# Startup of the first feed-forward block: when the left operand of its second step is fetched, and how its mixed sums are issued

A Trainium2 kernel in Tile, reviewed for correctness before it was run.

## The reference

~~~python
import math
import jax, jax.numpy as jnp
from jax import lax
import numpy as np
D_MODEL = 1024
BATCH = 1
SEQ = 1024
DEPTH = 1
D_MIX = D_MODEL
ATT_WIDTH = D_MIX // 2
SSD_WIDTH = D_MIX - ATT_WIDTH
HEAD_DIM = 64
N_Q_HEADS = ATT_WIDTH // HEAD_DIM
N_KV_HEADS = 2
Q_PER_KV = N_Q_HEADS // N_KV_HEADS
ROPE_AXIS_DIM = HEAD_DIM // 2
ROPE_THETA = 10000.0
Q_BLOCK = 128
GRID_W = 64
SSD_HEAD_DIM = 64
SSD_HEADS = SSD_WIDTH // SSD_HEAD_DIM
SSD_GROUPS = 2
HEADS_PER_GROUP = SSD_HEADS // SSD_GROUPS
D_STATE = 128
CONV_WIDTH = 5
CONV_CH = SSD_WIDTH + 2 * SSD_GROUPS * D_STATE
CHUNK = 128
N_DIRS = 2
D_FF = 2816
PLE_DIM = 256
N_NORMS = 4
ALPHA = (2.0 * DEPTH) ** 0.25
BETA = (8.0 * DEPTH) ** -0.25
SPLIT_SIZES = [N_Q_HEADS * HEAD_DIM, N_KV_HEADS * HEAD_DIM, N_KV_HEADS * HEAD_DIM,
               SSD_WIDTH, SSD_WIDTH, SSD_GROUPS * D_STATE, SSD_GROUPS * D_STATE,
               N_DIRS * SSD_HEADS]
IN_PROJ_WIDTH = sum(SPLIT_SIZES)
SPLIT_POINTS = [int(v) for v in np.cumsum(SPLIT_SIZES)[:-1]]
LN_EPS = 1e-5
RMS_EPS = 1e-6
kernel_name = "hymba_attn_ssd_macaron_deepnorm_block"
def _layer_norm(x, g, b):
    xf = x.astype(jnp.float32)
    mu = jnp.mean(xf, axis=-1, keepdims=True)
    var = jnp.mean(jnp.square(xf - mu), axis=-1, keepdims=True)
    y = (xf - mu) * lax.rsqrt(var + LN_EPS) * g.astype(jnp.float32) + b.astype(jnp.float32)
    return y.astype(x.dtype)
def _rms(xf, w):
    return xf * lax.rsqrt(jnp.mean(jnp.square(xf), axis=-1, keepdims=True) + RMS_EPS) * w.astype(jnp.float32)
def _swiglu(x, w_in, w_out):
    gate, up = jnp.split(x @ w_in, 2, axis=-1)
    return (jax.nn.silu(gate) * up) @ w_out
def _axial_rope_tables(S):
    rows = S // GRID_W
    row = jnp.repeat(jnp.arange(rows, dtype=jnp.float32), GRID_W)
    col = jnp.tile(jnp.arange(GRID_W, dtype=jnp.float32), rows)
    inv = ROPE_THETA ** (-jnp.arange(0, ROPE_AXIS_DIM, 2, dtype=jnp.float32) / ROPE_AXIS_DIM)
    ang = jnp.concatenate([row[:, None] * inv, col[:, None] * inv], axis=-1)
    return jnp.cos(ang), jnp.sin(ang)
def _apply_rope(xf, cos, sin):
    xr = xf.reshape(*xf.shape[:-1], HEAD_DIM // 2, 2)
    x0, x1 = xr[..., 0], xr[..., 1]
    c = cos[None, :, None, :]
    s = sin[None, :, None, :]
    return jnp.stack([x0 * c - x1 * s, x0 * s + x1 * c], axis=-1).reshape(xf.shape)
def _block_attention(q, k, v):
    B, S = q.shape[0], q.shape[1]
    nblk = S // Q_BLOCK
    scale = HEAD_DIM ** -0.5
    qb = q.reshape(B, nblk, Q_BLOCK, N_KV_HEADS, Q_PER_KV, HEAD_DIM).transpose(1, 0, 2, 3, 4, 5)
    def one_block(qi):
        s = jnp.einsum('bqhgd,bkhd->bhgqk', qi, k, preferred_element_type=jnp.float32) * scale
        pr = jax.nn.softmax(s, axis=-1)
        return jnp.einsum('bhgqk,bkhd->bqhgd', pr.astype(v.dtype), v)
    out = lax.map(one_block, qb)
    return out.transpose(1, 0, 2, 3, 4, 5).reshape(B, S, N_Q_HEADS * HEAD_DIM)
def _ssd_scan(xh, dt, a, bm, cm):
    B, S = xh.shape[0], xh.shape[1]
    nc = S // CHUNK
    G, R, P, N = SSD_GROUPS, HEADS_PER_GROUP, SSD_HEAD_DIM, D_STATE
    xd = (xh * dt[..., None]).reshape(B, nc, CHUNK, G, R, P)
    adt = (dt * a).reshape(B, nc, CHUNK, G, R).transpose(0, 3, 4, 1, 2)
    a_cum = jnp.cumsum(adt, axis=-1)
    b_c = bm.reshape(B, nc, CHUNK, G, N)
    c_c = cm.reshape(B, nc, CHUNK, G, N)
    tril = jnp.tril(jnp.ones((CHUNK, CHUNK), dtype=bool))
    seg = a_cum[..., :, None] - a_cum[..., None, :]
    Lmat = jnp.exp(jnp.where(tril, seg, -jnp.inf))
    cb = jnp.einsum('bclgn,bcsgn->bcgls', c_c, b_c)
    y_diag = jnp.einsum('bcgls,bgrcls,bcsgrp->bclgrp', cb, Lmat, xd)
    decay_states = jnp.exp(a_cum[..., -1:] - a_cum)
    states = jnp.einsum('bcsgn,bgrcs,bcsgrp->bcgrpn', b_c, decay_states, xd)
    chunk_decay = jnp.exp(a_cum[..., -1])
    def step(h, inp):
        st, d = inp
        return h * d[..., None, None] + st, h
    h0 = jnp.zeros((B, G, R, P, N), jnp.float32)
    _, prev = lax.scan(step, h0, (jnp.moveaxis(states, 1, 0), jnp.moveaxis(chunk_decay, 3, 0)))
    prev = jnp.moveaxis(prev, 0, 1)
    y_off = jnp.einsum('bclgn,bcgrpn,bgrcl->bclgrp', c_c, prev, jnp.exp(a_cum))
    return (y_diag + y_off).reshape(B, S, G, R, P)
def setup_inputs(seed: int = 0) -> dict:
    key = jax.random.key(seed)
    ks = jax.random.split(key, 21)
    L = DEPTH
    nrm = jax.random.normal
    x = nrm(ks[0], (BATCH, SEQ, D_MODEL), jnp.float32)
    p = nrm(ks[1], (DEPTH, BATCH, SEQ, PLE_DIM), jnp.float32)
    ln_g = 1.0 + 0.02 * nrm(ks[2], (L, N_NORMS, D_MODEL), jnp.float32)
    ln_b = 0.02 * nrm(ks[3], (L, N_NORMS, D_MODEL), jnp.float32)
    ffn1_w_in = nrm(ks[4], (L, D_MODEL, 2 * D_FF), jnp.float32) * D_MODEL ** -0.5
    ffn1_w_out = nrm(ks[5], (L, D_FF, D_MODEL), jnp.float32) * (D_FF ** -0.5 * BETA)
    w_in = nrm(ks[6], (L, D_MODEL, IN_PROJ_WIDTH), jnp.float32) * D_MODEL ** -0.5
    q_norm = 1.0 + 0.02 * nrm(ks[7], (L, HEAD_DIM), jnp.float32)
    k_norm = 1.0 + 0.02 * nrm(ks[8], (L, HEAD_DIM), jnp.float32)
    conv_w = nrm(ks[9], (L, CONV_WIDTH, CONV_CH), jnp.float32) * CONV_WIDTH ** -0.5
    conv_b = 0.02 * nrm(ks[10], (L, CONV_CH), jnp.float32)
    dt0 = jnp.exp(jax.random.uniform(ks[11], (L, N_DIRS, SSD_HEADS), jnp.float32,
                                     minval=math.log(1e-3), maxval=math.log(1e-1)))
    dt_bias = dt0 + jnp.log(-jnp.expm1(-dt0))
    a_log = jnp.log(jax.random.uniform(ks[12], (L, N_DIRS, SSD_HEADS), jnp.float32, minval=1.0, maxval=16.0))
    d_skip = 1.0 + 0.1 * nrm(ks[13], (L, SSD_HEADS), jnp.float32)
    ssd_norm = 1.0 + 0.02 * nrm(ks[14], (L, SSD_WIDTH), jnp.float32)
    w_out = nrm(ks[15], (L, D_MIX, D_MODEL), jnp.float32) * (D_MIX ** -0.5 * BETA)
    ffn2_w_in = nrm(ks[16], (L, D_MODEL, 2 * D_FF), jnp.float32) * D_MODEL ** -0.5
    ffn2_w_out = nrm(ks[17], (L, D_FF, D_MODEL), jnp.float32) * (D_FF ** -0.5 * BETA)
    ple_w = nrm(ks[18], (L, PLE_DIM, D_MODEL), jnp.float32) * (PLE_DIM ** -0.5 * BETA)
    ple_gate_w = nrm(ks[19], (L, D_MODEL, D_MODEL), jnp.float32) * D_MODEL ** -0.5
    ple_gate_b = 0.02 * nrm(ks[20], (L, D_MODEL), jnp.float32)
    return {"x": x, "p": p, "ln_g": ln_g, "ln_b": ln_b,
            "ffn1_w_in": ffn1_w_in, "ffn1_w_out": ffn1_w_out,
            "w_in": w_in, "q_norm": q_norm, "k_norm": k_norm,
            "conv_w": conv_w, "conv_b": conv_b, "dt_bias": dt_bias, "a_log": a_log,
            "d_skip": d_skip, "ssd_norm": ssd_norm, "w_out": w_out,
            "ffn2_w_in": ffn2_w_in, "ffn2_w_out": ffn2_w_out,
            "ple_w": ple_w, "ple_gate_w": ple_gate_w, "ple_gate_b": ple_gate_b}
def reference(x, p, ln_g, ln_b, ffn1_w_in, ffn1_w_out, w_in, q_norm, k_norm,
              conv_w, conv_b, dt_bias, a_log, d_skip, ssd_norm, w_out,
              ffn2_w_in, ffn2_w_out, ple_w, ple_gate_w, ple_gate_b):
    B, S, _ = x.shape
    cos, sin = _axial_rope_tables(S)
    G, R, P = SSD_GROUPS, HEADS_PER_GROUP, SSD_HEAD_DIM
    for i in range(DEPTH):
        x = _layer_norm(ALPHA * x + 0.5 * _swiglu(x, ffn1_w_in[i], ffn1_w_out[i]), ln_g[i, 0], ln_b[i, 0])
        u = x @ w_in[i]
        q, k, v, z, xs, bm, cm, dt_raw = jnp.split(u, SPLIT_POINTS, axis=-1)
        qf = _rms(q.reshape(B, S, N_Q_HEADS, HEAD_DIM).astype(jnp.float32), q_norm[i])
        kf = _rms(k.reshape(B, S, N_KV_HEADS, HEAD_DIM).astype(jnp.float32), k_norm[i])
        qh = _apply_rope(qf, cos, sin).astype(x.dtype)
        kh = _apply_rope(kf, cos, sin).astype(x.dtype)
        vh = v.reshape(B, S, N_KV_HEADS, HEAD_DIM)
        att_out = _block_attention(qh, kh, vh)
        xbc = jnp.concatenate([xs, bm, cm], axis=-1)
        cw = conv_w[i].astype(xbc.dtype).reshape(CONV_WIDTH, 1, CONV_CH)
        xbc = lax.conv_general_dilated(xbc, cw, window_strides=(1,),
                                       padding=[(CONV_WIDTH // 2, CONV_WIDTH // 2)],
                                       dimension_numbers=('NWC', 'WIO', 'NWC'),
                                       feature_group_count=CONV_CH)
        xbc = jax.nn.silu(xbc.astype(jnp.float32) + conv_b[i].astype(jnp.float32))
        xs_c, bm_c, cm_c = jnp.split(xbc, [SSD_WIDTH, SSD_WIDTH + G * D_STATE], axis=-1)
        xh = xs_c.reshape(B, S, G, R, P)
        bm_c = bm_c.reshape(B, S, G, D_STATE)
        cm_c = cm_c.reshape(B, S, G, D_STATE)
        dt_all = jax.nn.softplus(dt_raw.astype(jnp.float32).reshape(B, S, N_DIRS, G, R)
                                 + dt_bias[i].astype(jnp.float32).reshape(N_DIRS, G, R))
        a_all = -jnp.exp(a_log[i].astype(jnp.float32)).reshape(N_DIRS, G, R)
        y_f = _ssd_scan(xh, dt_all[:, :, 0], a_all[0], bm_c, cm_c)
        y_b = jnp.flip(_ssd_scan(jnp.flip(xh, 1), jnp.flip(dt_all[:, :, 1], 1), a_all[1],
                                 jnp.flip(bm_c, 1), jnp.flip(cm_c, 1)), 1)
        y = y_f + y_b + d_skip[i].astype(jnp.float32).reshape(G, R)[:, :, None] * xh
        y = y.reshape(B, S, SSD_WIDTH) * jax.nn.silu(z.astype(jnp.float32))
        y = _rms(y.reshape(B, S, G, SSD_WIDTH // G), jnp.ones((), jnp.float32)).reshape(B, S, SSD_WIDTH)
        ssd_out = (y * ssd_norm[i].astype(jnp.float32)).astype(x.dtype)
        mix = jnp.concatenate([att_out, ssd_out], axis=-1) @ w_out[i]
        x = _layer_norm(ALPHA * x + mix, ln_g[i, 1], ln_b[i, 1])
        x = _layer_norm(ALPHA * x + 0.5 * _swiglu(x, ffn2_w_in[i], ffn2_w_out[i]), ln_g[i, 2], ln_b[i, 2])
        e = p[i] @ ple_w[i]
        gate = jax.nn.sigmoid(x @ ple_gate_w[i] + ple_gate_b[i])
        x = _layer_norm(ALPHA * x + gate * e, ln_g[i, 3], ln_b[i, 3])
    return x
_drawn_inputs = setup_inputs
def setup_inputs(seed=0):
    import zlib
    import numpy as np
    out = dict(_drawn_inputs(seed))
    spreads = {}
    factors = {'q_norm': 26.806,
     'k_norm': 27.905,
     'conv_b': 5.873,
     'd_skip': 6.392,
     'ssd_norm': 26.29,
     'ple_gate_b': 28.977}
    for name, (base, spread) in spreads.items():
        noise = np.random.default_rng([zlib.crc32(name.encode()), seed]).standard_normal(out[name].shape)
        drawn = base * np.exp(spread * noise) if base else spread * noise
        out[name] = __import__('jax').numpy.asarray(drawn.astype(out[name].dtype))
    for name, factor in factors.items():
        out[name] = (out[name] * factor).astype(out[name].dtype)
    return out
~~~

## The kernel before

This version deadlocked:

~~~text
DeadlockException: Deadlock detected!
Tile raw_180 (needed by I-181, InstDMACopy from kernel.py::76) is waiting for a slot of tag 'raw' (without tag= or offset=, a tile's tag is its name) of pool 'rawp' (bufs=5); all of that tag's slots are held by raw_151, raw_153, raw_155, raw_157, raw_159.
Tile xh10_400 (needed by I-448, InstTensorCopy from kernel.py::188) is waiting for a slot of tag 'xh10' (without tag= or offset=, a tile's tag is its name) of pool 'xp' (bufs=1); all of that tag's slots are held by xh10_130.
If the tiles on a line above must be live at the same time, raise bufs= for their tag or give some of them another tag.
  line 1618, in kernel: with tile.TileContext(nc, schedule_with_timeline_sim=True) as tc:
~~~

Parts that the change does not touch are left out, as marked.

~~~python
import math
from contextlib import ExitStack, contextmanager
import numpy as np
import concourse.bass as bass
import concourse.tile as tile
from concourse import mybir
F32 = mybir.dt.float32
F32R = mybir.dt.float32r
BF16 = mybir.dt.bfloat16
AF = mybir.ActivationFunctionType
ALU = mybir.AluOpType
AX = mybir.AxisListType
PSUM = bass.MemoryType.PSUM
DRAM = bass.MemoryType.DRAM
P = 128
S = 1024
D = 1024
NT = S // P
KD = D // P
DFF = 2816
NF = DFF // P
NP = NF // 2
HD = 64
NQ = 8
NKV = 2
SSDH = 8
ALPHA = 2.0 ** 0.25
LN_EPS = 1e-5
RMS_EPS = 1e-6
NEG = -1e30
class Layer:
    def __init__(self, ctx, tc, I, out):
        self.ctx, self.tc, self.nc, self.I, self.out = ctx, tc, tc.nc, I, out
        self.const = ctx.enter_context(tc.tile_pool(name="const", bufs=1))
        self.big = ctx.enter_context(tc.tile_pool(name="big", bufs=2, space=PSUM))
        self.sm = ctx.enter_context(tc.tile_pool(name="sm", bufs=4, space=PSUM))
        self.dram = ctx.enter_context(tc.tile_pool(name="dram", bufs=1, space=DRAM))
        self.small = ctx.enter_context(tc.tile_pool(name="small", bufs=4))
        self.ring = ctx.enter_context(tc.tile_pool(name="ring", bufs=10))
        self.xp = ctx.enter_context(tc.tile_pool(name="xp", bufs=1))
        nc = self.nc
        self.ident = self.const.tile([P, P], F32, name="ident")
        self.mhalf = self.const.tile([P, 16], F32, name="mhalf")
        nc.gpsimd.memset(self.mhalf, -0.5)
        self.pend = []
    def psb(self):
        return self.big.tile([P, 1024], F32, name="big")
    def pss(self):
        return self.sm.tile([P, 512], F32, name="sm")
    @contextmanager
    def in_order(self, *engines):
# ... lines 52 to 59 left out
        for i in traced[start:]:
            if i.engine in engines:
                if i.engine in before:
                    self.tc.add_manual_dep(i, before[i.engine].name, dep, reason="in_order")
# ... lines 64 to 71 left out
    def open_raw(self, ctx, n):
        self.rp = ctx.enter_context(self.tc.tile_pool(name="rawp", bufs=n, side="right"))
    def raw(self, src, n=1024):
        r = self.rp.tile([P, 1024], F32, name="raw")
        self.nc.sync.dma_start(out=r[:, :n], in_=src)
        return r
    def split(self, src, n=512, pool=None, eng=None):
        return self.split_into((pool or self.ring).tile([P, 2, 512], F32R, name="blk"), src, n, eng)
    def split_later(self, src):
        b = self.ring.tile([P, 2, 512], F32R, name="blk")
# ... lines 82 to 87 left out
    def wload(self, src, pool=None):
        r = self.raw(src)
        return [self.split(r[:, i * 512:(i + 1) * 512], pool=pool) for i in range(2)]
    def mm3(self, ps, pairs):
        n = 3 * len(pairs)
# ... lines 93 to 97 left out
    def newton(self, r, v, n):
        V = self.nc.vector
        t = self.small.tile([P, 16], F32, name="rs_t")[:, :n]
# ... lines 101 to 107 left out
    def unit(self, h, u):
        return [self.xp.tile([P, 4, 512], F32R, name=f"x{'hl'[j]}{h}{u}") for j in range(2)]
# ... lines 110 to 114 left out
    def load_ln(self, i, pool, names=("ln_g", "ln_b")):
        nc = self.nc
        g, b = (pool.tile([P, D], F32, name=n) for n in names)
# ... lines 118 to 120 left out
    def ln_stats(self, a, size=512):
        nc = self.nc
        n = D // size
        st = self.small.tile([P, 4, 6], F32, name="ln_st")[:, :n]
# ... lines 125 to 129 left out
    def ln_rest(self, st, a):
        k = self.small.tile([P, 8], F32, name="ln_k")
# ... lines 132 to 145 left out
    def ln_factors(self, k):
        V = self.nc.vector
# ... lines 148 to 151 left out
    def ln_apply(self, a, k, gb, n=1):
        V = self.nc.vector
# ... lines 154 to 194 left out
    def mixed_sums(self, g, u, tmp, G):
        left, steps = self.mixed_steps(g, u, tmp, G)
        for do in steps:
            do()
        return left
    def mixed_steps(self, g, u, tmp, G):
        a11, a12, a21, a22 = g[:, :512], g[:, 512:], u[:, :512], u[:, 512:]
        s1, s2, s3, s4 = (tmp.tile([P, 512], F32, name=f"s{i + 1}") for i in range(4))
# ... lines 203 to 207 left out
    def gate_blocks(self, g):
        return [self.split(g[:, i * 512:(i + 1) * 512]) for i in range(2)]
    def ffn_first(self, X, tmp, sg, g):
        w = self.gate_blocks(g)
# ... lines 212 to 219 left out
    def right_sums(self, c, i, wo):
        nc, V = self.nc, self.nc.vector
        pool = c.enter_context(self.tc.tile_pool(name=f"wsum{i}", bufs=1))
        to = [self.dram.tile([4, P, 512], F32, name=f"wT{i}_{q}") for q in range(NP)]
# ... lines 224 to 229 left out
        def load(q):
            w1, w2 = (pool.tile([P, D], F32, name=n) for n in ("wr1", "wr2"))
            nc.sync.dma_start(out=w1, in_=wo[2 * q])
            nc.sync.dma_start(out=w2, in_=wo[2 * q + 1])
            return w1, w2, pool.tile([P, 512], F32, name="wt2")
        def sums(q, w1, w2, t):
            V.tensor_tensor(out=w1[:, lo], in0=w1[:, hi], in1=w1[:, lo], op=ALU.subtract)
            V.tensor_tensor(out=t, in0=w2[:, hi], in1=w1[:, lo], op=ALU.subtract)
# ... lines 238 to 242 left out
        def step(n):
            q = n // 2
            if n % 2:
                return sums(q, *tiles[q])
            with self.behind(mybir.EngineType.SP):
                store()
# ... lines 249 to 251 left out
    def left_factors(self, i, tmp):
        nc, V = self.nc, self.nc.vector
        hS = [self.dram.tile([7, P, 512], F32, name=f"hS{i}_{j}") for j in range(NP)]
        lo, hi = slice(0, 512), slice(512, 1024)
        even = []
        def store(f, h):
            def put(k, src):
                nc.sync.dma_start(out=hS[f // 2][k], in_=src)
            def combine(name, a, b, op=ALU.subtract):
                t = tmp.tile([P, 512], F32, name=name)
# ... lines 262 to 277 left out
    def ffn_rest(self, X, tmp, to, blocks, p1, sg, between=(), G=None):
        between = list(between)
        nc = self.nc
        V, G, A = nc.vector, G or nc.gpsimd, nc.scalar
        b2, b1, b3, b22, b4 = blocks
        u2, u3, p5 = (tmp.tile([P, 512], F32, name=name) for name in ("u2", "u3", "p5"))
        V.tensor_tensor(out=u2, in0=p1, in1=self.product(b2, X["T2"]), op=ALU.add)
        if between:
            between.pop(0)()
# ... lines 287 to 291 left out
        G.tensor_tensor(out=p5, in0=u3, in1=p5, op=ALU.add)
        V.tensor_tensor(out=u3, in0=u3, in1=self.product(b22, X["T4"]), op=ALU.add)
        V.tensor_tensor(out=sg[:, 512:], in0=u2, in1=self.product(b4, X["B22"]), op=ALU.add)
        A.activation(out=sg, in_=sg, func=AF.Silu)
# ... lines 296 to 298 left out
    def ffn_h(self, X, wi, tmp, store, pre=(), done=0, aside=None, raws=(), mixed=None, G1=None):
        nc = self.nc
        def first(f):
            g, u = raws if f == done and raws else (self.raw(wi[f, 0]), self.raw(wi[f, 1]))
            p1, sg = pre[f] if f < len(pre) else self.ffn_first(X, tmp, tmp.tile([P, S], F32, name="sg"), g)
            return (g, u, tmp), p1, sg
        prev = None
        for f in range(done, NF + 1):
            s = first(f) if f < NF else None
            self.pop(2)
            if prev:
                left = mixed if f == done + 1 and mixed else self.mixed_sums(*prev[0], self.nc.gpsimd)
                self.ffn_rest(X, tmp, lambda h: store(f - 1, h), [b() if callable(b) else self.split(b) for b in left], *prev[1:], G=nc.vector if f == NF else G1 if f == done + 1 else None)
            for _ in range(0 if f < 4 or not aside else 2 if f % 4 == 0 and f > 4 else 1):
                aside.pop(0)()
            prev = s
    def slot(self):
        names = [f"x{j}{h}{u}" for h in range(2) for u in range(2) for j in "hl"]
        self.slots = (self.slots + 1) % 8
        return self.xp.tile([P, 4, 512], F32R, name=names[self.slots])
    def ring_raw(self, src):
        r = self.ring.tile([P, 1024], F32, name="blk")
        self.nc.sync.dma_start(out=r, in_=src)
        return r
    def ffn_strassen(self, c, hS, wo, wT, acc, load, affine, hooks, last):
        nc = self.nc
        V, A = nc.vector, nc.scalar
        mp = c.enter_context(self.tc.tile_pool(name="macc", bufs=1))
        scale = 0.5 / ALPHA
        lo, hi = slice(0, 512), slice(512, 1024)
        C = {"11": (0, lo), "12": (0, hi), "21": (4, lo), "22": (4, hi)}
        M = {}
# ... lines 331 to 333 left out
        def fetch(n):
            (k, right, _), j = products[n // NP], n % NP
            raws[n] = self.ring.tile([P, 2, 512], F32, name="blk")
            nc.sync.dma_start(out=raws[n][:, 0], in_=hS[j][k])
            nc.sync.dma_start(out=raws[n][:, 1], in_=right(j))
        def split(n):
            r = raws.pop(n)
            b = parts[n] = self.slot().rearrange("p (b l) c -> p b l c", l=2)
# ... lines 342 to 368 left out
        for p, (_, _, to) in enumerate(products):
            if p == 0 or p == 3:
                i = 1 if p == 0 else 5
                M[i] = [mp.tile([P, 512], F32, name=f"M{i}{q}") for q in range(4)]
# ... lines 373 to 375 left out
            for j in range(NP):
# ... lines 377 to 379 left out
                while made < min(n + 6, NP * len(products)):
                    split(made)
                    made += 1
                if (p, j) in loads:
                    behind(loads[p, j])
                for work in hooks.get((p, j), ()):
                    work()
                b = parts.pop(n)
                for q in range(4):
# ... lines 389 to 402 left out
    def ffn_y(self, c, i, x, hS, wo, wT, weights, after=None, xln=None):
        tc = self.tc
        other = c.enter_context(tc.tile_pool(name=f"other{i}", bufs=8))
        tp = c.enter_context(tc.tile_pool(name=f"ysum{i}", bufs=1))
        pools = [c.enter_context(tc.tile_pool(name=f"acc{i}{side}", bufs=1, side=side)) for side in ("right", "left")]
        acc = [pools[t // 4].tile([P, D], F32, name=f"acc{i}_{t}") for t in range(NT)]
# ... lines 409 to 411 left out
        def affine(t0, m):
            if xln is None:
                return
            V = self.nc.vector
# ... lines 416 to 420 left out
        def in_other(src):
            r = self.ring_raw(src)
            blocks.extend(self.split(r[:, k * 512:(k + 1) * 512], pool=other) for k in range(2))
        lnp = []
        new = []
# ... lines 426 to 443 left out
        def tables():
            with self.behind(mybir.EngineType.SP):
                lnp.extend(self.load_ln(i, tp, ("s1", "s2")))
        hooks[1, 7] = [tables]
        for t in range(4):
# ... lines 449 to 455 left out
        with ExitStack() as c2:
            if xln is not None:
                xgb = self.load_ln(xln, c2.enter_context(tc.tile_pool(name="xgb", bufs=1, side="right")))
            self.ffn_strassen(c2, hS, wo, wT, acc, load, affine, hooks, last)
        self.rp = c.enter_context(tc.tile_pool(name=f"rawy{i}", bufs=2))
        return acc, new, blocks, tp, turn
    def begin(self, pool, tmp, spare):
        nc, I = self.nc, self.I
        V, A = nc.vector, nc.scalar
        self.eD = self.dram.tile([NT, P, D], F32, name="eD")
        a = slice(0, 512)
        first = [pool.tile([P, 4, 512], F32, name=f"xET4{j}") for j in "hl"]
        first = [t[:, k] for t in first for k in range(4)]
        todo = []
        kept = [where.tile([P, 4, 512], F32, name=name) for where, name in ((self.xp, "xh10"), (self.xp, "xl10"), (pool, "xET3h"), (self.xp, "xl11"))]
        def loaded(src):
            r, b = first.pop(0), self.ring.tile([P, 2, 512], F32R, name="blk")
# ... lines 473 to 483 left out
        pT, we = [[], []], [[], []]
        def load_p(h, k):
            pT[h].append(loaded(I["pT"][:, k, h * 512:(h + 1) * 512]))
        def load_e(n, k):
            we[n].append(loaded(I["we"][n][:, k * 512:(k + 1) * 512]))
        for k in range(2):
            load_p(0, k)
            load_e(0, k)
        for load in (load_e, load_p):
            for k in range(2):
                load(1, k)
        nc.sync.dma_start(out=self.ident, in_=I["ident"])
        raws = []
        for k in range(4):
            for src in (I["xT"][:, k], I["xT"][:, k + 4]):
                i = len(raws)
                if i < 7:
                    r = self.rp.tile([P, D], F32, name="raw") if i < 5 else spare.tile([P, D], F32, name=f"wr{i - 4}")
                    nc.sync.dma_start(out=r, in_=src)
                    raws.append((r[:, :512], r[:, 512:]))
                else:
                    raws.append([tmp.tile([P, 512], F32, name=n) for n in ("h1", "h2")])
                    for j, r in enumerate(raws[-1]):
                        nc.sync.dma_start(out=r, in_=src[:, j * 512:(j + 1) * 512])
        sg = [tmp.tile([P, S], F32, name="sg") for f in range(3)]
        gu = self.xp.tile([P, 4, 512], F32, name="xh11").rearrange("p (a b) c -> p a (b c)", b=2)
        for dst, f, j in ((sg[0], 0, 0), (sg[1], 1, 0), (gu[:, 0], 0, 0), (gu[:, 1], 0, 1), (sg[2], 2, 0)):
            nc.sync.dma_start(out=dst, in_=I["wi1"][f, j])
        u1 = tmp.tile([P, S], F32, name="sg")
        nc.sync.dma_start(out=u1, in_=I["wi1"][1, 1])
        g1 = self.raw(I["wi1"][1, 0])
        (r11, r12), (r21, r22) = ([[r[j] for r in raws[i::2]] for j in range(2)] for i in range(2))
        s = [tmp.tile([P, 512], F32, name=f"s{k + 1}") for k in range(4)]
        for b, r in todo:
            self.split_into(b, r)
        X = dict(B11=self.unit(0, 0), B21=self.unit(0, 1))
        def rest(n):
            return [pool.tile([P, 4, 512], F32R, name=f"xE{n}{j}") for j in "hl"]
        X["T2"] = rest("T2")
        def put(name, k, src):
            return lambda: self.put(X, name, k, a, src)
        def less(out, x, y):
            return lambda: V.tensor_tensor(out=out, in0=x, in1=y, op=ALU.subtract)
        w = {}
        def left(f, i):
            def do():
                w[f, i] = self.split(sg[f][:, i * 512:(i + 1) * 512])
            return do
        def sum1(k):
            return [less(r11[k], r12[k], r11[k]), less(s[k], r22[k], r11[k])]
        def staggered(first, then):
            return first(0) + sum((first(k + 1) + then(k) for k in range(3)), []) + then(3)
        def b11(k):
            return [put("B11", k, r11[k])]
        def b21(k):
            return [put("B21", k, r21[k])]
        def t2(k):
            return [put("T2", k, s[k])]
        def sum4(k):
            return [less(r21[k], r21[k], s[k])]
        beside = [[], b11(0) + b21(0), [], b11(1) + b21(1) + sum1(0), [], b11(2) + b21(2) + sum1(1), b11(3) + b21(3) + sum1(2), sum1(3),
                  t2(0) + sum4(0), t2(1) + sum4(1), t2(2) + sum4(2), t2(3) + sum4(3), [left(0, 0), left(0, 1)], [left(1, 0), left(1, 1)], [], []]
        units = [(t, n) for u in range(2) for n in range(2) for t in range(u * 4, u * 4 + 4)]
        for i, ((t, n), work) in enumerate(zip(units, beside)):
            ple_unit(i, t, n)
            for do in work:
                do()
        work = []
        X["T1"], X["T3"], X["T4"] = self.unit(1, 0), rest("T3"), rest("T4")
        a11, a12, a21, a22 = (gu[:, i, j * 512:(j + 1) * 512] for i in range(2) for j in range(2))
        m = [tmp.tile([P, 512], F32, name=f"s{k + 1}") for k in range(4)]
        blocks0 = []
        def block(src):
            return lambda: blocks0.append(self.split(src))
        work += [lambda: V.tensor_tensor(out=m[0], in0=a21, in1=a22, op=ALU.add), less(m[1], m[0], a11), block(m[1]), block(m[0])]
        work += [put("T1", k, r11[k]) for k in range(4)] + [left(2, 0), left(2, 1), less(m[2], a11, a21)]
        work += staggered(lambda k: [less(r12[k], r22[k], r12[k])], lambda k: [put("T3", k, r12[k])])
        work += [block(m[2]), less(m[3], a12, m[1])]
        work += [put("T4", k, r21[k]) for k in range(4)]
        work += [block(a22), block(m[3])]
        X["B22"] = None
        def b22(k):
            def do():
                X["B22"] = X["B22"] or self.unit(1, 1)
                self.put(X, "B22", k, a, r22[k])
            return do
        left1, sums1 = self.mixed_steps(g1, u1, tmp, V)
        blocks1 = list(left1)
        def block1():
            b = self.split(left1[0])
            blocks1[0] = lambda: b
        work += sums1[:2] + [b22(k) for k in range(4)] + [block1] + sums1[2:]
        pre = []
        for f, n in enumerate((5, 6, 7)):
            p1 = sg[f][:, 512:]
            p = [self.product(w[f, i], X[b]) for i, b in enumerate(("B11", "B21"))]
            for _ in range(n):
                work.pop(0)()
            A.copy(out=p1, in_=p[0])
            V.tensor_tensor(out=sg[f][:, :512], in0=p1, in1=p[1], op=ALU.add)
            pre.append((p1, sg[f]))
        for do in work:
            do()
        return X, pre, blocks0, (g1, u1), blocks1
    def in_proj(self, c, xT):
        nc, tc, I = self.nc, self.tc, self.I
        vpool = c.enter_context(tc.tile_pool(name="qkv", bufs=1))
        V = vpool.tile([P, NT, NKV, 2, HD], F32R, name="V")
        pool = c.enter_context(tc.tile_pool(name="qk", bufs=1))
        K = pool.tile([P, NKV, 2, S], F32R, name="K")
        Q = pool.tile([P, NQ, S], F32R, name="Q")
        self.qkv = (Q, K, V)
        self.dt = self.decays.tile([P, NT, 16], F32, name="dt")
        with ExitStack() as c2:
            self.qkv_part(c2, xT)
        with ExitStack() as c2:
            self.xn_pool, wk = (c2.enter_context(tc.tile_pool(name=n, bufs=2)) for n in ("xturn", "xwork"))
            prep = self.ssd_prep(c2.enter_context(tc.tile_pool(name="prep", bufs=1)))
            self.xbc_part(c2, wk, xT, prep)
    def bcast(self, pool, name, key, n):
        t = pool.tile([P, n], F32, name=name)
        self.nc.sync.dma_start(out=t, in_=self.I[key].broadcast_to([P, n]))
        return t
    def kv_weights(self, part):
        if part == 0:
            self.wkv = []
        for k in ((0,), (3, 6))[part]:
            n = min(3, KD - k)
            r = self.raw(self.I["wkv"][:, k * 272:(k + n) * 272], n * 272)
            self.wkv += [self.split(r[:, i * 272:(i + 1) * 272], 272) for i in range(n)]
    def kv(self, t, xT):
        ps = self.pss()
        prs = []
        for k, x in enumerate(self.tok(xT, t)):
# ... lines 618 to 631 left out
    def qkv_part(self, c, xT):
        nc, tc, I = self.nc, self.tc, self.I
        Q, K, V = self.qkv
        tabs = c.enter_context(tc.tile_pool(name="tabs", bufs=1))
        wk = c.enter_context(tc.tile_pool(name="qwork", bufs=2))
        cs = tabs.tile([P, NT, HD], F32, name="cs")
        sn = tabs.tile([P, NT, HD], F32, name="sn")
# ... lines 639 to 641 left out
        T = {}
        def tables(nm, scale):
            w = self.bcast(tabs, f"w_{nm}", f"{nm}n", HD)
            ws = self.bcast(tabs, f"ws_{nm}", f"{nm}ns", HD)
            T1 = tabs.tile([P, NT, HD], F32, name="T1")
            T2 = tabs.tile([P, NT, HD], F32, name="T2")
# ... lines 648 to 650 left out
        def norm(ps, nh):
            v = ps.rearrange("p (h d) -> p h d", d=HD)
            sq = wk.tile([P, nh, HD], F32, name="sq")
            nc.scalar.activation(out=sq, in_=v, func=AF.Square)
            ss = self.small.tile([P, 16], F32, name="ss")[:, :nh]
            nc.vector.reduce_sum(ss, sq, axis=AX.X)
            nc.vector.tensor_scalar(out=ss, in0=ss, scalar1=1.0 / HD, scalar2=RMS_EPS, op0=ALU.mult, op1=ALU.add)
            r = self.small.tile([P, 16], F32, name="qr")[:, :nh]
            nc.gpsimd.tensor_tensor(out=r, in0=ss, in1=self.mhalf[:, :nh], op=ALU.pow)
            return v, nh, sq, ss, r
        def rope(v, nh, m, ss, r, nm, t):
            self.newton(r, ss, nh)
            qn = wk.tile([P, nh, HD], F32, name="qn")
# ... lines 664 to 673 left out
        NK = NKV * HD
# ... lines 675 to 682 left out
        def kv_back(t, st):
            kn = rope(*st, "k", t).unsqueeze(2).broadcast_to([P, NKV, 2, HD])
            kd = wk.tile([P, NKV, 2, 2, HD], F32R, name="qs", bufs=4)
# ... lines 686 to 696 left out
        def q_back(t, st):
            qs = wk.tile([P, NQ, 2, HD], F32R, name="qs", bufs=4)
# ... lines 699 to 745 left out
    def xbc_part(self, c, wk, xT, prep):
        nc, tc, I = self.nc, self.tc, self.I
        zwk = c.enter_context(tc.tile_pool(name="zwork2", bufs=1))
        tabs = c.enter_context(tc.tile_pool(name="xtab", bufs=1))
        cw = tabs.tile([P, 8, 6], F32, name="cw")
        nc.sync.dma_start(out=cw, in_=I["cw"])
        self.xbn = self.dram.tile([NT, P, 768], F32, name="xbn")
        self.bcT = self.dram.tile([P, 4, S], F32, name="bcT")
# ... lines 754 to 762 left out
        for j in range(8):
            a = wk.tile([P, S], F32, name="conv", bufs=3)
# ... lines 765 to 785 left out
            if j < 6:
                xn = self.xn_pool.tile([P, NT, P], F32, name="xn_t")
# ... lines 788 to 801 left out
    def z_tile(self, t, ps, wk):
        z = wk.tile([P, 512], F32, name="z")
        self.nc.scalar.activation(out=z, in_=ps, func=AF.Silu)
        self.nc.sync.dma_start(out=self.zd[t], in_=z)
    def z_part(self, c, xT, turn, between):
        wk = c.enter_context(self.tc.tile_pool(name="zwork", bufs=2))
        self.zd = self.dram.tile([NT, P, 512], F32, name="zd")
# ... lines 809 to 813 left out
    def z_last(self, xT, aside):
        nc, V = self.nc, self.nc.vector
        ps = self.z_product(NT - 1, xT)
        r = self.ring.tile([P, 1024], F32, name="blk")
# ... lines 818 to 828 left out
    def ssd_prep(self, wk):
        nc, tc, I = self.nc, self.tc, self.I
        V = nc.vector
        N16 = NT * 16
        def tmp(nm, dt=F32):
            return wk.tile([P, N16], dt, name=nm)
# ... lines 835 to 849 left out
        A = self.bcast(wk, "pa", "a_log", 16)
        nc.scalar.activation(out=A, in_=A, func=AF.Exp)
        ldt = wk.tile([P, 2, NT, 8], F32, name="ldt")
# ... lines 853 to 855 left out
        adt = wk.tile([P, 2, NT, 8], F32, name="adt")
        for d in range(2):
            V.scalar_tensor_tensor(out=adt[:, d], in0=self.dt[:, :, d * 8:d * 8 + 8], scalar=-1.0, in1=A[:, d * 8:d * 8 + 8].unsqueeze(1).broadcast_to([P, NT, 8]), op0=ALU.mult, op1=ALU.mult)
        tri = wk.tile([P, 3, P], F32, name="tri")
# ... lines 860 to 865 left out
        self.Fn = wk.tile([P, NT, 16], F32, name="Fn")
# ... lines 867 to 869 left out
        self.eF = const.tile([P, NT, 16], F32, name="eF")
        nc.scalar.activation(out=self.eF, in_=self.Fn, func=AF.Exp)
        self.cd = const.tile([P, NT, 16], F32, name="cd")
        self.sdt = const.tile([P, NT, 16], F32, name="sdt")
# ... lines 874 to 880 left out
        self.sc = [self.dram.tile([2, 3, NT, 8, P], BF16, name=f"sc{i}") for i in range(2)]
# ... lines 882 to 886 left out
        FT = [wk.tile([64, 2, P], F32, name=f"FT{i}") for i in range(2)]
        nc.scalar.copy(out=FT[0], in_=pr[0:64, 0:256].rearrange("p (d l) -> p d l", d=2))
        V.tensor_tensor(out=FT[1], in0=FT[0], in1=pl[0:64, 0:256].rearrange("p (d l) -> p d l", d=2), op=ALU.subtract)
        for w in range(2):
            parts = wk.tile([64, 3, 2, P], BF16, name="Fparts")
# ... lines 892 to 897 left out
    def attention(self, c, mixT, aside, begin):
        nc, tc = self.nc, self.tc
        Q, K, V = self.qkv
        pp = c.enter_context(tc.tile_pool(name="prob", bufs=2))
        ev = c.enter_context(tc.tile_pool(name="attev", bufs=1))
        pt_pool = c.enter_context(tc.tile_pool(name="ptp", bufs=1))
        units = [(qh, hp, hh) for qh in range(2) for hp in range(NQ // 2) for hh in range(2)]
        st = {}
        def scores(i):
            qh, hp, hh = units[i // 4]
            qt, h = i % 4, hp * 2 + hh
            if qt == 0:
                if hh == 0:
                    st[qh, hp] = dict(
                        raw=ev.tile([P, 512], F32, name="a_raw", bufs=2),
                        rsum=self.small.tile([P, 2, 4], F32, name="rsum"))
                st[qh, hp, hh] = [[p.tile([P, 4, 512], F32R, name=n) for n in names] for p, names in (
# ... lines 915 to 922 left out
        def softmax(i, ps):
            qh, hp, hh = units[i // 4]
            qt = i % 4
            nm = self.small.tile([P, 1], F32, name="nm")
            nc.vector.tensor_reduce(out=nm, in_=ps, axis=AX.X, op=ALU.max, negate=True)
            pr = pp.tile([P, S], F32, name="pr")
# ... lines 929 to 945 left out
        def values(u, part):
# ... lines 947 to 958 left out
            del st[qh, hp, hh]
            raw, rsum = st[qh, hp]["raw"], st[qh, hp]["rsum"]
            tmp = ev.tile([64, 512], F32, name="a_tmp")
            nc.scalar.copy(out=tmp, in_=po[64:128])
            nc.vector.tensor_tensor(out=raw[hh * 64:(hh + 1) * 64], in0=po[0:64], in1=tmp, op=ALU.add)
            if hh:
                rinv = self.small.tile([P, 2, 4], F32, name="rinv")
                nc.vector.reciprocal(rinv, rsum)
                rx = ev.tile([P, 4, 2, 64], F32, name="rx")
                nc.gpsimd.tensor_copy(rx, rinv.rearrange("p h q -> p q h").unsqueeze(3).broadcast_to([P, 4, 2, 64]))
                st["norm"] = (qh, hp, rx, raw)
        def normalise():
            if "norm" not in st:
                return
            qh, hp, rx, raw = st.pop("norm")
            R = self.pss()
            for qt in range(4):
                nc.tensor.matmul(R[:, qt * P:(qt + 1) * P], lhsT=rx[:, qt].rearrange("p h d -> p (h d)"), rhs=self.ident, start=True, stop=True)
            nc.vector.tensor_tensor(out=raw, in0=raw, in1=R, op=ALU.mult)
            hi, lo = (x[:, hp] for x in mixT[qh][0])
            nc.gpsimd.tensor_copy(hi, raw)
            nc.gpsimd.tensor_tensor(out=lo, in0=raw, in1=hi.bitcast(F32), op=ALU.subtract)
        n = 4 * len(units)
        for i in range(n + 8):
# ... lines 983 to 997 left out
    def chunk(self, ch):
        ld = self.ld
        xb = ld.tile([P, 768], F32, name="xb")
        self.nc.sync.dma_start(out=xb, in_=self.xbn[ch])
        bc = ld.tile([P, 4, P], F32, name="bc")
# ... lines 1003 to 1014 left out
    def offdiag(self, pool, state, d, ch, bc, y):
# ... lines 1016 to 1019 left out
        t_ = pool.tile([P, 512], F32, name="toff")
        nc.vector.tensor_tensor(out=self.heads(t_), in0=self.heads(po), in1=self.per_head(self.eF[:, ch, d * 8:d * 8 + 8]), op=ALU.mult)
        nc.vector.tensor_tensor(out=y, in0=y, in1=t_, op=ALU.add)
    def next_state(self, pool, state, d, ch, xb):
        nc = self.nc
        xs = pool.tile([P, 512], F32, name="xs")
# ... lines 1026 to 1029 left out
        new = pool.tile([P, 512], F32, name="state")
# ... lines 1031 to 1039 left out
    def ssd_tables(self, pool):
        nc, I, V = self.nc, self.I, self.nc.vector
        G = nc.gpsimd
        self.LT = LT = [pool.tile([P, NT, P], BF16, name=f"LT{d}") for d in range(2)]
        self.RT = [pool.tile([P, 8, P], BF16, name=f"RT{b}") for b in range(2)]
        self.mask = pool.tile([P, 2, P], BF16, name="mask")
        self.idb = pool.tile([P, P], BF16, name="idb")
        rraw, mraw = (self.ring.tile([P, 8, P], F32, name="blk") for n in range(2))
# ... lines 1048 to 1056 left out
        dsk = pool.tile([P, 16], F32, name="dsk")
# ... lines 1058 to 1066 left out
    def ssd_right(self, c, loaded, fillers):
        nc, tc = self.nc, self.tc
        V = nc.vector
        ep = c.enter_context(tc.tile_pool(name="sexp", bufs=2))
        two = c.enter_context(tc.tile_pool(name="stwo", bufs=2))
        self.accr = c.enter_context(tc.tile_pool(name="accr", bufs=2))
# ... lines 1073 to 1075 left out
        def front(ch):
# ... lines 1077 to 1082 left out
            E = []
            for d in range(2):
# ... lines 1085 to 1089 left out
                e = ep.tile([P, 8, P], F32, name=("Ef", "Eb")[d], bufs=2 + d)
# ... lines 1091 to 1095 left out
            cb = two.tile([P, 2, P], F32, name="cb")
            nc.scalar.copy(out=cb, in_=pcb[:, :256].rearrange("p (g l) -> p g l", g=2))
            return xb, bc, E, cb
        def mid(ch, xb, bc, E, cb):
            y = two.tile([P, 512], F32, name="y", bufs=3)
            V.tensor_tensor(out=self.heads(y), in0=self.heads(xb[:, :512]), in1=self.per_head(dsk), op=ALU.mult)
            V.tensor_tensor(out=E[1], in0=E[1], in1=E[0], op=ALU.add)
            W = E[1]
# ... lines 1104 to 1113 left out
        F, B = {}, {}
# ... lines 1115 to 1132 left out
    def ssd_left(self, c, loaded, late, mixT, fillers):
        nc, tc = self.nc, self.tc
        V = nc.vector
        two = c.enter_context(tc.tile_pool(name="lwork", bufs=2))
        snorm = late.tile([P, 512], F32, name="snorm", bufs=1)
        nc.sync.dma_start(out=snorm, in_=self.I["ssd_norm"].broadcast_to([P, 512]))
        rest = {}
        def load(ch):
            if ch > 3:
                loaded[ch] = self.chunk(ch)
            y = two.tile([P, 512], F32, name="y2", bufs=4)
            nc.sync.dma_start(out=y, in_=self.yd[ch])
            zs = late.tile([P, 512], F32, name="zs")
# ... lines 1146 to 1158 left out
        for ch in range(NT):
# ... lines 1160 to 1172 left out
            ss = self.small.tile([P, 2], F32, name="yss")
            for g in range(2):
                sq = late.tile([P, 256], F32, name="ysq")
                nc.scalar.activation(out=sq, in_=y[:, g * 256:(g + 1) * 256], func=AF.Square, accum_out=ss[:, g:g + 1])
            V.tensor_scalar(out=ss, in0=ss, scalar1=1.0 / 256, scalar2=RMS_EPS, op0=ALU.mult, op1=ALU.add)
            r = self.small.tile([P, 2], F32, name="yr")
# ... lines 1179 to 1196 left out
    def gate(self, c, xT, turn, acc, wg, lnp):
        nc, tc, I = self.nc, self.tc, self.I
        wk = c.enter_context(tc.tile_pool(name="gwork", bufs=2))
        one = c.enter_context(tc.tile_pool(name="gone", bufs=1))
# ... lines 1201 to 1204 left out
        for t in range(NT):
            e = wk.tile([P, D], F32, name="ge")
            nc.sync.dma_start(out=e, in_=self.eD[t])
            blocks = [(0, 512), (512, 512)] if t < NT - 1 else [(0, 512), (512, 256), (768, 256)]
            for b, (start, size) in enumerate(blocks):
# ... lines 1210 to 1215 left out
                s = wk.tile([P, 512], F32, name="gs")[:, :size]
# ... lines 1217 to 1233 left out
    def ffn_work(self, c, i):
        tc = self.tc
        one = c.enter_context(tc.tile_pool(name=f"fw{i}", bufs=1))
        out = c.enter_context(tc.tile_pool(name=f"fo{i}", bufs=4))
        class Work:
            def more(self):
                self.rest = c.enter_context(tc.tile_pool(name=f"fx{i}", bufs=1))
            def all(self):
                self.left = c.enter_context(tc.tile_pool(name=f"fl{i}", bufs=1))
            def tile(self, shape, dt, name):
                if name == "sg":
                    return out.tile(shape, dt, name=name)
                if name in ("h1", "h2"):
                    return self.left.tile(shape, dt, name=name)
                if name in ("u2", "u3", "p5", "h3"):
                    return self.rest.tile(shape, dt, name=name)
                return one.tile(shape, dt, name=name)
        return Work()
    def run(self):
        nc, tc, I = self.nc, self.tc, self.I
        stop = I.get("_stop", 99)
        pad = self.ctx.enter_context(tc.tile_pool(name="pad", bufs=1, side="right"))
        nc.gpsimd.memset(pad.tile([P, 8], F32, name="pad"), 0.0)
        rctx = ExitStack()
        self.open_raw(rctx, 5)
        y0 = self.dram.tile([NT, P, D], F32, name="y0")
        with ExitStack() as c:
            pool = c.enter_context(tc.tile_pool(name="xE", bufs=1))
# ... lines 1262 to 1266 left out
            with self.in_order(mybir.EngineType.Activation, mybir.EngineType.DVE):
                X, pre, blocks0, raws1, blocks1 = self.begin(pool, tmp, wpool)
            self.ffn_rest(X, tmp, lambda h: store(0, h), blocks0, *pre[0], G=nc.vector)
            self.ffn_h(X, I["wi1"], tmp, store, pre, 1, steps, raws1, blocks1, nc.vector)
        with ExitStack() as c:
            rctx.close()
# ... lines 1273 to 1284 left out
        self.decays = dctx.enter_context(tc.tile_pool(name="decays", bufs=1))
        tables = dctx.enter_context(tc.tile_pool(name="srows", bufs=1))
        with ExitStack() as c:
            self.in_proj(c, xT)
            rctx.close()
            with self.behind(mybir.EngineType.SP):
                tabs = self.ssd_tables(tables)
            blocks0, aside = [], []
            def begin():
                self.z_last(xT, aside)
                early = [self.ring_raw(I["wm"][k]) for k in range(4)]
                aside.extend(tabs)
                aside.extend(lambda i=i, r=r: blocks0.append(self.split(r[:, i * 512:(i + 1) * 512])) for i in range(2) for r in early)
            mixT = [[self.unit(h, 0)] for h in range(2)]
            with ExitStack() as c2:
                self.attention(c2, mixT, aside, begin)
        self.open_raw(rctx, 2)
        y1 = self.dram.tile([NT, P, D], F32, name="y1")
        y2 = self.dram.tile([NT, P, D], F32, name="y2")
        self.yd = self.dram.tile([NT, P, 512], F32, name="yd")
        wm = [[], []]
        def weights(half):
            if half:
                blocks = []
                for i in range(2):
                    for k in (4, 6):
                        r = self.rp.tile([P, 1024], F32, name="raw")
                        halves = [r[:, j * 512:(j + 1) * 512] for j in range(2)]
                        for j, h in enumerate(halves):
                            nc.sync.dma_start(out=h, in_=I["wm"][k + j, :, i * 512:(i + 1) * 512])
                        blocks += [self.split(h) for h in halves]
            else:
                blocks = blocks0
            wm[half].extend(zip(blocks[:4], blocks[4:]))
        def attention_half(t, a):
            nc.sync.dma_start(out=a, in_=y0[t])
            self.out_proj(t, 0, wm[0], mixT, a)
        sctx = ExitStack()
        late = sctx.enter_context(tc.tile_pool(name="slate", bufs=2))
        self.ld = sctx.enter_context(tc.tile_pool(name="sload", bufs=4))
        loaded = {}
        with ExitStack() as c:
            def spilled(t):
                a = self.accr.tile([P, D], F32, name="accr")
# ... lines 1329 to 1336 left out
        ap = actx.enter_context(tc.tile_pool(name="acc1", bufs=8, side="right"))
        self.open_raw(rctx, 2)
        gT, bT = (self.const.tile([P, KD], F32, name=n) for n in ("gT", "bT"))
# ... lines 1340 to 1342 left out
        def resident(t):
            acc[t] = ap.tile([P, D], F32, name="acc1")
# ... lines 1345 to 1347 left out
        class Row:
            def __init__(row, t):
                if t < 3:
                    acc[t] = ap.tile([P, D], F32, name="acc1")
                    nc.sync.dma_start(out=acc[t], in_=y1[t])
                row.t, row.a = t, acc[t]
                row.st = self.small.tile([P, 4, 6], F32, name="ln_st")[:, :2]
# ... lines 1355 to 1368 left out
        F = {}
# ... lines 1370 to 1385 left out
        with ExitStack() as xc:
            pool = xc.enter_context(tc.tile_pool(name="xE", bufs=1))
            X = {n: [pool.tile([P, 4, 512], F32R, name=f"xE{n}{j}") for j in "hl"] for n in ("T1", "T2", "T3")}
            X["B11"], X["B21"], X["B22"] = self.unit(0, 0), self.unit(0, 1), self.unit(1, 0)
            V = nc.vector
            tmp = self.ffn_work(xc, 1)
            tmp.more()
            def w(i, j, to=None):
                r = self.ring.tile([P, 1024], F32, name="blk") if to is None else to
# ... lines 1395 to 1397 left out
            sgs = [tmp.tile([P, S], F32, name="sg") for f in range(4)]
# ... lines 1399 to 1444 left out
            flip(2)
            blocks0 = {}
            pre = []
            X["T4"] = self.unit(1, 1)
            def left_block(i):
                blocks0[i], do = self.split_later(left[i])
                return do
            with self.in_order(mybir.EngineType.Activation, mybir.EngineType.DVE):
                left, sums = self.mixed_steps(g0, u0, tmp, V)
                later(*sums[:2])
                plain(0)
                later(*sums[2:])
                plain(2)
                r5, r6, r7 = (Row(t) for t in (5, 6, 7))
# ... lines 1459 to 1479 left out
                s = {t: Sums(t, tmp.tile([P, 512], F32, name=n)) for t, n in ((4, "u3"), (5, "u2"))}
# ... lines 1481 to 1491 left out
                later(lo_a22, t14, t15)
                pre.append(self.first_kept(sgs[0], p0))
                w3, lo3 = gate(sgs[3])
                lo_s1 = left_block(1)
# ... lines 1496 to 1498 left out
                s.update({t: Sums(t, tmp.tile([P, 512], F32, name=n)) for t, n in ((6, "h3"), (7, "p5"))})
# ... lines 1500 to 1509 left out
                t17 = s[7].put1()
                pre.append(self.first_sum(sgs[1], p1))
                p2 = first(w2)
                later(t16, t17)
                p3 = first(w3)
                in_turn([s[t].three for t in range(4, NT)])
                pre.append(self.first_kept(sgs[2], p2))
                left_block(2)()
                pre.append(self.first_kept(sgs[3], p3))
                in_turn([s[t].four for t in range(4, NT)])
                left_block(4)()
                g1, u1 = w(1, 0), w(1, 1)
                left, sums = self.mixed_steps(g1, u1, tmp, V)
                later(*sums[:2])
                in_turn([s[t].last for t in range(4, NT)])
                later(*sums[2:])
            blocks0 = [blocks0[i] for i in range(5)]
            hS, store = self.left_factors(1, tmp)
            self.ffn_rest(X, tmp, lambda h: store(0, h), blocks0, *pre[0], G=V)
            actx.close()
            self.open_raw(rctx, 4)
            tmp.all()
            _, wT, steps = self.right_sums(xc, 1, I["wo2"])
            self.ffn_h(X, I["wi2"], tmp, store, pre, 1, steps, raws=(g1, u1), mixed=left)
        with ExitStack() as c:
            rctx.close()
# ... lines 1536 to 1543 left out
def host_arrays(inputs):
    f = {k: np.asarray(v, np.float32) if np.asarray(v).dtype == np.float32 else np.asarray(v) for k, v in inputs.items()}
    c = np.ascontiguousarray
    A = {}
# ... lines 1548 to 1608 left out
def kernel(**inputs):
# ... lines 1610 to 1613 left out
    for name, a in host_arrays(inputs).items():
        arrays[f"in_{name}_dram"] = a
        I[name] = nc.dram_tensor(f"in_{name}_dram", a.shape, mybir.dt.from_np(a.dtype), kind="ExternalInput").ap()
    out = nc.dram_tensor("out_0_dram", (S, D), F32, kind="ExternalOutput").ap()
# ... lines 1618 to 1622 left out
~~~

## The change

The start of the kernel overlaps the PLE products, the preparation of the transposed input for the first feed-forward block, and the first left-hand sums of its second step. The gate half of that step, `g1`, is now fetched by a closure in the work list. By then the five raw buffers holding the transposed input have begun to retire, and the PLE stores are already queued. The two leading sums run in that closure. The first split and the remaining two sums follow the B22 writes, and all of it is handed to `ffn_h` as before.

~~~diff
--- before.py
+++ after.py
@@ -510,9 +510,8 @@
         for dst, f, j in ((sg[0], 0, 0), (sg[1], 1, 0), (gu[:, 0], 0, 0), (gu[:, 1], 0, 1), (sg[2], 2, 0)):
             nc.sync.dma_start(out=dst, in_=I["wi1"][f, j])
         u1 = tmp.tile([P, S], F32, name="sg")
         nc.sync.dma_start(out=u1, in_=I["wi1"][1, 1])
-        g1 = self.raw(I["wi1"][1, 0])
         (r11, r12), (r21, r22) = ([[r[j] for r in raws[i::2]] for j in range(2)] for i in range(2))
         s = [tmp.tile([P, 512], F32, name=f"s{k + 1}") for k in range(4)]
         for b, r in todo:
             self.split_into(b, r)
@@ -566,14 +565,16 @@
             def do():
                 X["B22"] = X["B22"] or self.unit(1, 1)
                 self.put(X, "B22", k, a, r22[k])
             return do
-        left1, sums1 = self.mixed_steps(g1, u1, tmp, V)
-        blocks1 = list(left1)
-        def block1():
-            b = self.split(left1[0])
-            blocks1[0] = lambda: b
-        work += sums1[:2] + [b22(k) for k in range(4)] + [block1] + sums1[2:]
+        next1 = []
+        def first_sums():
+            g1 = self.raw(I["wi1"][1, 0])
+            left, sums = self.mixed_steps(g1, u1, tmp, V)
+            sums[0]()
+            sums[1]()
+            next1.extend((left, sums, g1))
+        work += [first_sums] + [b22(k) for k in range(4)]
         pre = []
         for f, n in enumerate((5, 6, 7)):
             p1 = sg[f][:, 512:]
             p = [self.product(w[f, i], X[b]) for i, b in enumerate(("B11", "B21"))]
@@ -583,9 +584,13 @@
             V.tensor_tensor(out=sg[f][:, :512], in0=p1, in1=p[1], op=ALU.add)
             pre.append((p1, sg[f]))
         for do in work:
             do()
-        return X, pre, blocks0, (g1, u1), blocks1
+        left, sums, g1 = next1
+        b2 = self.split(left[0])
+        sums[2]()
+        sums[3]()
+        return X, pre, blocks0, (g1, u1), [lambda: b2, *left[1:]]
     def in_proj(self, c, xT):
         nc, tc, I = self.nc, self.tc, self.I
         vpool = c.enter_context(tc.tile_pool(name="qkv", bufs=1))
         V = vpool.tile([P, NT, NKV, 2, HD], F32R, name="V")
~~~

## The check

The check is the build for the chip, then a run in the instruction-level simulator with its race detector on. The run must end, and the outputs must be finite and agree with the reference within bounds. The ways it can end:

A. it passes
B. a data race: two accesses to the same memory (SBUF, PSUM or DRAM) that nothing orders, a PSUM bank conflict among them
C. a semaphore race: a wait that different increments can meet, or an increment or clear that is not ordered with a wait and can change what the wait sees
D. deadlock or hang: instructions wait on each other for ever, whether the build finds the cycle, the simulator stops, or the run times out
E. NaN or inf turns up in an output or on the way
F. wrong values: finite, but they differ from the reference by more than the check allows
G. a read of memory that was never written or still holds another tile's data, or an access out of bounds
H. the build refuses the kernel: no space, an operand or instruction that the hardware rules do not allow, or a check of the builder such as low-precision accumulation
I. the chip stops the program with an error

## The review, before the run

**Raw slots and the SP queue (highest risk).** The earlier cycle had two ends. `raw_180` (`g1`) wanted a sixth slot of five. The T1 write wanted `xh10`, still held by a `kept` tile. `kept` most plausibly stages the PLE results stored to `eD`, and its release then needs an SP store. `g1` was traced before those stores and could hold them back.

In the new order `self.raw(I["wi1"][1, 0])` is traced inside `first_sums`, after all sixteen `ple_unit` calls. No PLE store is now traced behind it.

**When `first_sums` runs.** The work list counts out as follows:

- 4 items for m0, m1 and two blocks: 0–3.
- 4 T1 writes: 4–7.
- `left(2,0)`, `left(2,1)` and m2: 8–10.
- 8 staggered T3 items: 11–18.
- block m2 and m3: 19–20.
- 4 T4 writes: 21–24.
- block a22 and block m3: 25–26.
- `first_sums`: 27.
- 4 B22 writes: 28–31.

The product loop pops 5+6+7 = 18, so item 27 runs in the final `for do in work`, and `next1` is filled before it is unpacked.

**Does a raw slot come free before item 27?** raws[0], [2] and [4] hold r11/r12 for k = 0, 1, 2. Their last readers are the T3 writes, items 13, 15 and 17. Three of the five slots therefore retire without anything after `g1`. raws[1] and raws[3] wait for the B22 writes, which follow `first_sums` on the ordered engines, but one slot is enough. DVE waiting on `g1` closes no cycle.

**Other reused slots.**

- `xh10`, `xl10`, `xET3h` and `xl11` come from `kept`, whose stores precede `g1`.
- `xh11` comes from `gu`, last read by items 20 and 25, before the first `b22`.
- `xET4h`/`xET4l` come from the `first` tiles, read by the `todo` splits.

**`s1`–`s4` (one slot each).** There are three generations: `s`, `m`, then those from `mixed_steps`. The last `m` reader is item 26. The third generation is now created after it.

**Ring, 10 slots.** Eight blocks serve pT/we, and `left(0,*)` fills the ring. `left(1,*)` reuses pT[0], which retires after unit 7. At `b2` at most w2 (2), blocks0 (5) and `b2` (1) must be live, which makes 8.

**`sg`, 4 slots.** Three pre-products and `u1` fill it. The next `sg` is requested at f=3, after `ffn_rest(1)` frees sg[0].

**Raw use in `ffn_h`.** At f=3 the live tiles are g1, g2, u2, g3 and u3, exactly five. g1 and u1 are consumed by the end of the f=2 iteration.

**Order and values.** The DVE/ACT sequence is the old one: two sums, B22, split of `left[0]`, two sums. `blocks0` is (m1, m0, m2, a22, m3), which fits `left[0]` as the second sum, complete after `sums[1]()`. `ffn_h` uses `mixed` only at `f == done + 1`, that is for step 1, together with `raws=(g1, u1)`. `b() if callable(b)` takes the lambda and splits the other four. Operands, precision and signs are unchanged.

**Names.** `left, sums, g1 = next1` rebinds `left`, which is also the local function `left(f, i)`. Every call of that function happens while `beside` and `work` are built, so the rebinding is harmless. Inside `first_sums`, `left` and `g1` are its own locals. `u1` is a closure over a tile whose load is already traced.

**Races and uninitialised reads.** The reused slots, the `g1` load and its readers all go through pool tiles. Their dependencies are tracked, and no hand-written semaphore is visible. `u1` and `g1` are fully loaded at 1024 columns. No new pool or shape is added.

**Least trusted place.** The lines of `ple_unit` and `behind` are not shown, so the claim that the PLE stores no longer wait behind `g1` rests on trace order. If the scheduler parked SP on a ready load that lacks a slot, the cycle would return. That behaviour would also break any in-place load/store loop on one queue, so it is unlikely.

A 0.83, B 0.02, C 0.01, D 0.09, E 0.01, F 0.02, G 0.01, H 0.01, I 0.00

Forecast: A

## The result

The version passed the check. It also gave the right result on a Trainium2 chip.

## Why

**What the earlier version settles.** The tool message numbers tiles and instructions in one series, and `begin` can be counted against it. Five `raw` tiles, each followed by its DMA, give raw_151, 153, 155, 157 and 159. Then come wr1 (161), wr2 (163), h1 and h2 (165, 166) with two DMAs, three `sg` tiles (169–171) and `gu` (172). Five loads (173–177), `u1` (178) and its load (179) follow. The next tile is 180, so raw_180 is `g1` and I-181 is its load.

In code order the `kept` tile xh10_130 comes first, then the five held raws, then `g1`, then the T1 tile xh10_400. Two waits follow:

- The `g1` load waited for a raw slot. In the work list each of the five raws has a last reader after the T1 writes: T3 for raws[0], [2] and [4], and B22 for raws[1] and [3].
- The first T1 write waited for xh10_130. For the cycle to close, that tile's release must have stood behind the `g1` load. A PLE store on SP fits, but the lines that would show it are left out.

**Why the moved load gets a slot.** `first_sums` is item 27 of the work list. `put("T3", k, r12[k])` for k = 0, 1, 2 stands at items 13, 15 and 17, and these are the last reads of raws[0], [2] and [4]. None of them depends on `g1`, so three slots can retire before it is needed.

Whichever of the first two sums reads `g1` (the matching `less(m[1], m[0], a11)` reads the gate half) then holds the `in_order` DVE sequence until the load lands. The load needs nothing that comes later in that sequence. raws[1] and [3] stay held until the B22 writes at items 28 and 29, but one free slot is enough. The load is also traced after all sixteen `ple_unit` calls, so no PLE store traced by those calls stands behind it in code order.

**What a small slip would do (not run).** If `first_sums` stood before item 11, a DVE sum in it would wait for `g1`. `g1` would wait for a raw slot, and every raw would still have a DVE reader later in the ordered list, among the `less(r12[k], r22[k], r12[k])` items. The cycle would be back by another road.

Two extra items near the front of the list would push `left(2, 1)` from index 9 to 11. The first two trips pop only 5 + 6 items, so the third trip's `self.product(w[f, i], X[b])` would look up a key that is not yet there. Unpacking `next1` before the final `for do in work` would find an empty list, because the loop over `(5, 6, 7)` pops only items 0–17.

**Why the numbers stay right.** The order of the sums is unchanged: `sums[0]`, `sums[1]`, four B22 writes, the split of `left[0]`, `sums[2]`, `sums[3]`. The fifth return value keeps its form: `[lambda: b2, *left[1:]]` gives one callable and the remaining sources. `b() if callable(b) else self.split(b)` handles both. `mixed` is used only at `f == done + 1`, where `prev` is the step that took `raws=(g1, u1)`.

The single-slot tags `s1`–`s4` now get their third set of tiles at item 27, after the last read of `m` at item 26. The name `left` is rebound only after every call of the local function `left(f, i)`.

**What stays open.** `ple_unit` and `behind` are left out, so the link from xh10_130 to the SP queue is inferred. The two versions differ materially only in when `g1` is requested and `mixed_steps` is called. That supports the inference without showing the link itself.

## On a chip

A simulator pass leaves open what physical state the kernel inherits. The Trainium skill's page "PSUM — Partial Sum Buffer" says that, within one runtime process, has_written bits and PSUM data persist from whatever kernel ran before on that core. The right result on a Trainium2 chip closes this for that one run; timing on the chip rests on nothing shown.

## The review in hindsight

The forecast was right. The deciding step was the count that put `first_sums` at item 27 and the T3 writes at "items 13, 15 and 17", followed by "one slot is enough". That shows the new request can get its slot from readers that come before it.

The review also kept its weak point in view. It called the role of `kept` only "most plausibly" a store stage and named `ple_unit` and `behind` as the least trusted place.

Two points are loose. It equated raw_180 with `g1` without counting, though the message's numbers allow an exact count.

It also wrote "At f=3 the live tiles are g1, g2, u2, g3, u3, exactly five" and then that g1 is consumed by the end of the f=2 iteration. If so, only four of them must be live at that request, and five is an upper bound. The identification of raw_180 was right, and neither point touches the conclusion.

## What to carry to other kernels

When a load is moved to break a slot deadlock, list the readers and writers of each tile that holds the tag. For at least one of those tiles, no reader or writer may depend on the new load, directly or through other waits, such as a forced order or another tag's slot. Then check what the consumer of the load holds up on an engine whose order is forced. Where a work list is popped in fixed portions, count the index of every item that was moved or added, because later code may rely on what has been popped by then.
